# A change to a kernel

A Trainium2 kernel in Tile for eight cores. Each change is traced through the code before it is run; then its result is given, and at the end why.

## The inputs

From the reference program:

~~~python
D_MODEL = 1024
BATCH = 1
SEQ = 512
DEPTH = 2
HEAD_DIM = 64
MIX_WIDTH = D_MODEL
N_HEADS_TOTAL = MIX_WIDTH // HEAD_DIM
N_HEADS_DIFF = N_HEADS_TOTAL // 4
N_HEADS_DIL = (N_HEADS_TOTAL - N_HEADS_DIFF) // 2
N_HEADS_NA = N_HEADS_TOTAL - N_HEADS_DIFF - N_HEADS_DIL
DIFF_QK_DIM = HEAD_DIM // 2
DIL_PATTERNS = ((128, 1), (512, 4), (2048, 16))
GRID_W = 64
NA_KH = 8
NA_KW = 16
D_FF = 2816
CONV_W = 3
ROPE_THETA = 10000.0
Q_BLOCK = 128
EPS = 1e-6
NEG = -1e30
kernel_name = "hybrid_diff_dilated_neighborhood_encoder"
_drawn_inputs = setup_float32
def setup_float32(seed: int = 0) -> dict:
    key = jax.random.key(0)
    ks = jax.random.split(key, 16)
    D = D_MODEL
    def nrm(k, shape, s):
        return jax.random.normal(k, shape, jnp.float32) * s
    return {
        "x": nrm(ks[0], (BATCH, SEQ, D), 1.0),
        "c": nrm(ks[1], (BATCH, D), 1.0),
        "w_ada": nrm(ks[2], (DEPTH, D, 6 * D), 0.5 * D ** -0.5),
        "b_ada": nrm(ks[3], (DEPTH, 6 * D), 0.02),
        "g_attn": 1.0 + nrm(ks[4], (DEPTH, D), 0.02),
        "w_in": nrm(ks[5], (DEPTH, D, 3 * MIX_WIDTH), D ** -0.5),
        "diff_lambda": nrm(ks[6], (DEPTH, 4, DIFF_QK_DIM), 0.1),
        "diff_subln": 1.0 + nrm(ks[7], (DEPTH, HEAD_DIM), 0.02),
        "na_rpb": nrm(ks[8], (DEPTH, N_HEADS_NA, 2 * NA_KH - 1, 2 * NA_KW - 1), 0.1),
        "w_out": nrm(ks[9], (DEPTH, MIX_WIDTH, D), MIX_WIDTH ** -0.5),
        "g_ffn": 1.0 + nrm(ks[10], (DEPTH, D), 0.02),
        "w_up": nrm(ks[11], (DEPTH, D, 2 * D_FF), D ** -0.5),
        "conv_w": nrm(ks[12], (DEPTH, CONV_W, D_FF), CONV_W ** -0.5),
        "conv_b": nrm(ks[13], (DEPTH, D_FF), 0.02),
        "w_down": nrm(ks[14], (DEPTH, D_FF, D), D_FF ** -0.5),
        "g_final": 1.0 + nrm(ks[15], (D,), 0.02),
    }
def setup_float32(seed=0):
    import zlib
    import numpy as np
    out = dict(_drawn_inputs(seed))
    spreads = {}
    factors = {'g_attn': 8.0,
     'diff_lambda': 8.0,
     'diff_subln': 8.0,
     'na_rpb': 8.0,
     'g_ffn': 6.884,
     'conv_b': 8.0,
     'g_final': 2.849}
    for name, (base, spread) in spreads.items():
        noise = np.random.default_rng([zlib.crc32(name.encode()), seed]).standard_normal(out[name].shape)
        drawn = base * np.exp(spread * noise) if base else spread * noise
        out[name] = __import__('jax').numpy.asarray(drawn.astype(out[name].dtype))
    for name, factor in factors.items():
        out[name] = (out[name] * factor).astype(out[name].dtype)
    return out
def setup_inputs():
    return {k: jnp.asarray(v).astype(jnp.bfloat16) for k, v in setup_float32(0).items()}
~~~

## The kernel

This version passes the check below. Parts that the changes do not touch are left out, as marked.

~~~python
import math
import numpy as np
import concourse.bass as bass
from concourse import mybir
BF = mybir.dt.bfloat16
F16 = mybir.dt.float16
F32 = mybir.dt.float32
ALU = mybir.AluOpType
ACT = mybir.ActivationFunctionType
AX = mybir.AxisListType
NEG = -1e30
GROUPS = [list(range(8))]
EPS = 1e-6
FL = 1088
P_A = ((0, 240), (240, 512))
P_B = ((0, 256), (256, 512))
P_D = ((0, 240), (240, 512))
# ... lines 18 to 77 left out
def kernel(tc, ins, outs):
# ... lines 79 to 81 left out
    it = nc.inline_tensor
# ... lines 83 to 91 left out
    with contextlib.ExitStack() as st:
# ... lines 93 to 95 left out
        pt = st.enter_context(tc.psum_pool(name="pt", bufs=2))
        scr = [nc.dram_tensor(f"toep{l}", (2, 8, FL), BF, kind="Internal") for l in range(2)]
        def T(shape, dt, name, tag=None):
            return wp.tile(shape, dt, name=name, tag=tag or name)
        def W(shape, dt, tag, bufs=None):
            return wk.tile(shape, dt, tag=tag, name=tag, bufs=bufs)
        def mm(tag="mm"):
            return ps.tile([128, 512], F32, tag=tag, name=tag)
        wada = [[None] * 6 for l in range(2)]
        def load_ada(l, i, q=sp):
            src = ins["w_ada"][l].rearrange("(p j) (s e f) -> p j s e f", j=8, s=6, e=8)
            wada[l][i] = wp.tile([128, 8, 128], BF, name=f"wada{l}{i}", tag="wada", bufs=8)
# ... lines 108 to 113 left out
        ident = T([128, 128], F32, "ident")
# ... lines 115 to 135 left out
        CHS = ((0, 128), (128, 128), (256, 96))
        win = [T([128, 8, 384], BF, f"win{l}") for l in range(2)]
        def load_win(l, which=(2, 3, 0, 1, 4, 5)):
            src = ins["w_in"][l].rearrange("(r p) f -> p r f", p=128)
            qa, qb = 64 * pid, 64 * pid + 768 * hiB
            offs = (qa + 1792 * hiA, 768 + qb, 256 + qa + 1920 * hiA, 1152 + qb, 512 + qa + 2048 * hiA, 1536 + qb)
# ... lines 142 to 152 stand in the diff
        toep = [T([128, 2, 896], BF, f"toep{l}") for l in range(2)]
        def scr_toep(l):
# ... lines 155 to 159 left out
        def load_toep(l):
            for sl in range(2):
                row = scr[l][sl, bass.ds(pid, 1), :]
                sp.dma_start(out=toep[l][:, sl], in_=bass.AP(row.tensor, row.offset + 1, [[1, 128], [1, 896]]))
        scr_toep(0)
        sp.dma_start(out=cmT[:], in_=d_cm[bass.ds(pid, 1)].rearrange("e p s f -> p (e s) f"))
# ... lines 166 to 193 left out
        ones_f = T([128, 128], F32, "ones_f")
        dve.memset(ones_f[:], 1.0)
        mhalf = T([128, 8], F32, "mhalf")
# ... lines 197 to 200 left out
        cs = T([128, 2, 8], F16, "cs")
# ... lines 202 to 204 left out
        dve.tensor_tensor(cs[:, 1], csf[:], cs[:, 0], ALU.subtract)
        id16, idb = T([128, 128], F16, "id16"), T([128, 128], BF, "idb")
        dve.tensor_copy(idb[:], ident[:])
        dve.tensor_copy(id16[:], ident[:])
        vc = T([128, 32], F32, "vc")
        def vec_cols():
            p = pt.tile([128, 4, 128], BF, tag="tp", name="tpv")
            pe.transpose(p[:, 0, 0:14], vec[0:14], idb[0:14, 0:14])
            dve.tensor_copy(vc[:, 0:14], p[:, 0, 0:14])
        xT = T([128, 8, 512], BF, "xT")
        ms0, rcol0, rms0 = T([128, 4], F32, "ms0"), T([128, 4], F32, "rcol0"), T([128, 4], F32, "rms0")
        def x_sq(t):
            xsq = W([128, 1024], BF, "xsq", 1)
            act.activation(xsq[:], x_n[:, t], ACT.Square, accum_out=ms0[:, t:t + 1])
        def x_tr(t):
            p = pt.tile([128, 8, 128], BF, tag="tp", name="tpx")
            for r in range(8):
                pe.transpose(p[:, r], x_n[:, t, 128 * r:128 * r + 128], idb[:])
            if t == 3:
                act.activation(xT[:, 0:4, 128 * t:128 * t + 128], p[:, 0:4], ACT.Copy)
                dve.tensor_copy(xT[:, 4:8, 128 * t:128 * t + 128], p[:, 4:8])
            else:
# ... lines 227 to 244 stand in the diff
            with tc.collective(replica_groups=GROUPS, shared_outs=[d[:] for d in dst], sems=len(dst), stream=stream) as cc:
                for d, s, p_, sem in zip(dst, src, pat, cc.sems):
                    n = cc.remote_dma_broadcast_einops(d[:], s[:], remote_sem=sem, repeat=p_)
                    cc.wait_inc(sem, n, acquire=[d[:]])
# ... lines 249 to 255 stand in the diff
        gather([m0g], [m0], [AG], "s0")
        x_tr(1)
# ... lines 258 to 286 stand in the diff
            pe.transpose(p[:, 0, 0:17], vec[0:17], idb[0:17, 0:17])
            for k, (o, n) in enumerate(CHS):
                pe.transpose(p[0:n, 1, 8 * k:8 * k + 8], cvec[:, o:o + n], idb[0:8, 0:8])
            dve.tensor_copy(vc[:, 14:17], p[:, 0, 14:17])
# ... lines 291 to 296 stand in the diff
                pool.tensor_tensor(pr[:, 0], dlam[:, l, 0:32], dlam[:, l, 32:64], ALU.mult)
                pool.tensor_tensor(pr[:, 1], dlam[:, l, 64:96], dlam[:, l, 96:128], ALU.mult)
                sm = W([128, 2], F32, "lsm")
                dve.tensor_reduce(sm[:], pr[:], AX.X, ALU.add)
                ex = W([128, 2], F32, "lex")
                act.activation(ex[:], sm[:], ACT.Exp)
                df = W([128, 1], F32, "ldf")
                dve.scalar_tensor_tensor(df[:], ex[:, 1:2], -lam_init, ex[:, 0:1], ALU.add, ALU.subtract)
                dve.tensor_tensor(lamn[:, l:l + 1], df[:], isd, ALU.mult)
                g1 = W([128, 64], F32, "lg1")
                pool.tensor_scalar(g1[:], subl[:, l], 1.0 - lam_init, -1.0, ALU.mult, ALU.add)
                pool.tensor_scalar(gv[:, l], g1[:], isd, 1.0, ALU.mult, ALU.add)
            p = pt.tile([128, 4, 128], BF, tag="tp", name="tpo")
            for t in range(4):
                pe.transpose(p[:, t], xo[:, t], idb[:])
# ... lines 312 to 350 stand in the diff
                pe.matmul(b[:, 0:384], lhsT=sh(r).to_broadcast([128, 128]), rhs=win[l][:, r], start=r == 0, stop=r == 7)
            o = T([128, 384], F16, f"bqkv{l}", "bqkv")
            act.activation(o[:], b[:, 0:384], ACT.Copy)
            return o
        def rope(l, q, s0, s1, dst):
# ... lines 356 to 363 stand in the diff
            dve.tensor_tensor(vT[:, s0:s1], vq[:, s0:s1], rb, ALU.mult)
        def v_tiles(v):
            tp = pt.tile([128, 4, 128], F16, tag="tp", name="tpvt")
# ... lines 367 to 428 stand in the diff
            nm = f"{l}{kind}{s0}"
            gi = 0 if kind == "a" else 1
            y = T([128, n], F16, "y" + nm, f"y{kind}{s0}")
            dve.tensor_scalar(y[:], X[:, s0:s1], gsc[l][:, gi:gi + 1], None, ALU.mult)
            yg, sg = T([128, 8, n], F16, "yg" + nm, f"yg{s0}" if kind == "f" else ("og0" if s0 == 0 else "og1")), T([128, 8, nt], F32, "sg" + nm, f"sg{kind}{s0}")
            gather([yg], [y], [AG], stream)
            sq = W([128, 272], BF, "xsq1")
            act.activation(sq[:, 0:n], X[:, s0:s1], ACT.Square)
            def stats():
                q = mm()
                s_ = T([128, nt], F32, "ss" + nm, f"ss{kind}{s0}")
# ... lines 440 to 442 left out
                for j in range(nt):
                    m = min(128, n - 128 * j)
                    pe.matmul(q[0:m, j:j + 1], lhsT=sq[:, 128 * j:128 * j + m], rhs=ones_b[:, 0:1], start=True, stop=True)
                dve.tensor_copy(s_[:, 0:nf], q[:, 0:nf])
                if n % 128:
                    dve.tensor_copy(s_[0:n % 128, nf:nt], q[0:n % 128, nf:nt])
                gather([sg], [s_], [AG], stream + "s")
            return yg, sg, stats
        def norm_cols(sg, n, rms):
            nt = (n + 127) // 128
            ms, rc = W([128, 4], F32, "msr", 3), W([128, 4], F32, "rcs", 3)
            dve.tensor_reduce(ms[:, 0:nt], sg[:].rearrange("p r t -> p t r"), AX.X, ALU.add)
            dve.tensor_scalar(ms[:, 0:nt], ms[:, 0:nt], EPS, None, ALU.add)
            pool.tensor_tensor(rc[:, 0:nt], ms[:, 0:nt], mhalf[:, 0:nt], ALU.pow)
            dg_ = W([128, 3, 128], F16, "dg16", 2)
            for j in range(nt):
                dve.tensor_scalar(dg_[:, j], id16[:], rc[:, j:j + 1], None, ALU.mult)
            dr = None
            if rms:
                rm = W([128, 4], F32, "rmr", 3)
                dve.tensor_tensor(rm[:, 0:nt], ms[:, 0:nt], rc[:, 0:nt], ALU.mult)
                dr = W([128, 3, 128], F16, "drm", 2)
                for j in range(nt):
                    dve.tensor_scalar(dr[:, j], id16[:], rm[:, j:j + 1], None, ALU.mult)
            return dg_, dr
        def norm_rows(dg_, n):
            b = mm()
            for j in range(0, n, 128):
                m = min(128, n - j)
                pe.matmul(b[:, j:j + m], lhsT=ones_h[:], rhs=dg_[:, j // 128, 0:m], start=True, stop=True)
            rb = W([128, 272], F32, "rb", 2)
            act.activation(rb[:, 0:n], b[:, 0:n], ACT.Copy)
            return rb
        def finish_send(i, s0, s1, cuts, stream):
            n = s1 - s0
            nt = len(cuts)
            xg = W([128, 272], F32, "xgf", 2)
            dve.tensor_scalar(xg[:, 0:n], X[:, s0:s1], vc[:, 16:17], None, ALU.mult)
            xq = W([128, 272], BF, "xsq1")
            act.activation(xq[:, 0:n], X[:, s0:s1], ACT.Square)
            q, q2 = mm(), mm()
            fs32 = T([128, nt, 66], F32, f"fs{i}")
            fs = fs32[:].bitcast(F16)
            dve.memset(fs32[:], 0.0)
            for k, (a, b) in enumerate(cuts):
                a, b = a - s0, b - s0
                pe.transpose(q[0:b - a, 128 * k:128 * k + 128], xg[:, a:b], ident[:])
                pe.matmul(q2[0:b - a, k:k + 1], lhsT=xq[:, a:b], rhs=ones_b[:, 0:1], start=True, stop=True)
            for k, (a, b) in enumerate(cuts):
                m = b - a
                if k % 2:
                    act.activation(fs[0:m, k, 0:128], q[0:m, 128 * k:128 * k + 128], ACT.Copy)
                else:
# ... lines 496 to 511 stand in the diff
                if k % 2:
                    act.activation(ot[0:m], fh[0:m, :, k, 0:128], ACT.Copy, scale=rf[0:m, k:k + 1])
                else:
                    dve.tensor_scalar(ot[0:m], fh[0:m, :, k, 0:128], rf[0:m, k:k + 1], None, ALU.mult)
                (sp, act)[k % 2].dma_start(out=outs[0][0, a:b, :], in_=ot[0:m].rearrange("p r f -> p (r f)"))
        pend = None
        vT = T([128, 512], F16, "vT")
        for l in range(2):
            v = T([128, 4, 128], F16, f"v{l}", "v")
            qs = [T([128, 512], F16, f"qs{l}{u}", f"qs{u}") for u in range(3)]
            if l == 0:
                sh0 = T([128, 8, 1], F16, "sh0")
                dve.tensor_copy(sh0[:], m0g[:, :, 1:2])
                wh = T([128, 8, 384], F16, "wh")
                wl = T([128, 8, 256], F16, "wl")
                def w_split(i):
                    cs_ = slice(128 * i, 128 * i + 128)
                    for r in range(8):
                        if r == 0 and i == 1:
                            dve.tensor_scalar(wh[:, r, cs_], win[0][:, r, cs_], m0g[:, r, 0:1], None, ALU.mult)
                        else:
                            act.activation(wh[:, r, cs_], win[0][:, r, cs_], ACT.Copy, scale=m0g[:, r, 0:1])
                        if i < 2:
                            dve.scalar_tensor_tensor(wl[:, r, cs_], win[0][:, r, cs_], m0g[:, r, 0:1], wh[:, r, cs_], ALU.mult, ALU.subtract)
                def proj(i):
                    q = mm()
# ... lines 538 to 540 left out
                            pe.matmul(q[:], lhsT=wl[:, r, 128 * i:128 * i + 128], rhs=xT[:, r], start=False, stop=False)
# ... lines 542 to 555 stand in the diff
                dve.tensor_tensor(toep[0][:], toep[0][:], cmT[:], ALU.add)
                kr, qr = mm(), mm()
                rope(0, kp, 0, 512, kr)
# ... lines 559 to 570 stand in the diff
                bb = qkv_bias(1, lambda r: shg[:, r, 1:2])
                pq = [mm() for i in range(3)]
                k16 = T([128, 512], F16, "k16", "kst0")
                kst = [k16, k16]
# ... lines 575 to 602 stand in the diff
            og = [None, None]
            yc = [None, None]
            def send_o(h):
                og[h] = T([128, 8, 256], F16, f"og{l}{h}", f"og{h}")
                gather([og[h]], [oT[h]], [AG], f"b{h}")
            def out_proj(h):
                s0, s1 = P_B[h]
                q = mm()
                for r in range(8):
                    pe.matmul(q[:, 0:256], lhsT=wout[l][:, r], rhs=og[h][:, r], start=r == 0, stop=r == 7)
                dve.scalar_tensor_tensor(X[:, s0:s1], q[:, 0:256], mod[l][:, 2:3], X[:, s0:s1], ALU.mult, ALU.add)
                yc[h] = norm_send(l, "f", s0, s1, f"c{h}")
            u = T([128, 3, 512], F16, f"u{l}", "u")
            a = T([128, 3, 512], F16, f"a{l}", "a")
            def up_mm(h, ks):
                s0, s1 = P_B[h]
                yg = yc[h][0]
                qq = []
                for k in ks:
                    o, m = CHS[k]
                    for s in range(2):
                        q = mm()
                        for r in range(8):
                            pe.matmul(q[0:m, 0:256], lhsT=wup[l][:, r, s, o:o + m], rhs=yg[:, r], start=r == 0, stop=r == 7)
                        qq.append((q, k, s))
                return qq
            def up_ev(h, qq, rb):
                s0, s1 = P_B[h]
                for q, k, s in qq:
                    m = CHS[k][1]
                    dst = g[0:m, k, 1 + s0:1 + s1] if s == 0 else u[0:m, k, s0:s1]
                    dve.tensor_tensor(dst, q[0:m, 0:256], rb[0:m, 0:256], ALU.mult)
            def glu(h, ks=(0, 1, 2)):
                d0, d1 = P_D[h]
                nd = d1 - d0
                for k in ks:
                    o, m = CHS[k]
                    z = mm()
                    for j in range(3):
                        pe.matmul(z[0:m, 0:nd], lhsT=cd[0:m, 3 * k + j, 0:m], rhs=g[0:m, k, d0 + j:d1 + j], start=j == 0, stop=j == 2)
                    t_ = W([128, 272], F32, "tz", 3)
                    act.activation(t_[0:m, 0:nd], z[0:m, 0:nd], ACT.Tanh, bias=cb[0:m, k:k + 1])
# ... lines 645 to 651 stand in the diff
                dp = T([128, 8, nd], F16, f"dp{l}{h}", ("wl", "wh")[h])
                for j in range(8):
                    q = mm()
                    for k, (o, m) in enumerate(CHS):
                        pe.matmul(q[:, 0:nd], lhsT=wdn[l][0:m, k, 128 * j:128 * j + 128], rhs=a[0:m, k, d0:d1], start=k == 0, stop=k == 2)
                    if j % 2:
                        act.activation(dp[:, j], q[:, 0:nd], ACT.Copy)
                    else:
                        dve.tensor_copy(dp[:, j], q[:, 0:nd])
                dg = T([128, 8, nd], F16, f"dg{l}{h}", ("dg0", "xT")[h])
                with tc.collective(replica_groups=GROUPS, shared_outs=[dg[:]], sems=1, stream=f"d{h}") as cc:
                    (sem,) = cc.sems
                    k = cc.remote_dma_broadcast_einops(dg[:], dp[:], remote_sem=sem, rearrange="R p S f -> S p R f")
                    cc.wait_inc(sem, k, acquire=[dg[:]])
                return dg
            def absorb(h, dg, l=l):
                d0, d1 = P_D[h]
                nd = d1 - d0
                q = mm()
                for r in range(8):
                    pe.matmul(q[:, 0:nd], lhsT=id16[:], rhs=dg[:, r], start=r == 0, stop=r == 7)
                dve.scalar_tensor_tensor(X[:, d0:d1], q[:, 0:nd], mod[l][:, 5:6], X[:, d0:d1], ALU.mult, ALU.add)
                if l == 0:
                    yg, sg, stats = norm_send(1, "a", d0, d1, f"a{h}")
# ... lines 676 to 733 stand in the diff
            else:
                finish_recv(r0)
                finish_recv(absorb(1, dg1))
~~~

## The check

Each version is built for the chip and then run in the instruction-level simulator with its race detector on. The run must end, and the outputs must be finite and agree with the reference within bounds. A version can fail by a data race, a semaphore race, a deadlock, NaN or inf, wrong values, a read of memory that it has not written, or a refusal by the build. The simulator fills memory that was never written with NaN and refuses most reads of bytes that still belong to an earlier tile. Tile gives a tile its slot at its first write; tiles of one tag take their slots in the order in which the code first writes them, while other ready work may be reordered; a deadlock over slots is found when the kernel is built.

## Change 1, to the kernel above

~~~diff
--- before.py
+++ after.py
@@ -142,11 +142,10 @@
             for i in which:
                 o = nc.s_assert_within(offs[i], 0, 3008, skip_runtime_bounds_check_because="pid is in range(8), so every head offset lies in w_in")
                 sp.dma_start(out=win[l][:, :, 64 * i:64 * i + 64], in_=src[:, :, bass.ds(o, 64)])
-        load_win(0, (2, 3, 0, 1))
+        load_win(0)
         tabT = T([128, 1156], F32, "tabT")
         sp.dma_start(out=tabT[:], in_=d_tab[bass.ds(pid, 1)].rearrange("e p f -> p (e f)"))
         cosT, sinT, rotT, mskT = tabT[:, 0:512], tabT[:, 512:1024], tabT[:, 1024:1152], tabT[:, 1152:1156]
-        load_win(0, (4, 5))
         anti = T([128, 128], BF, "anti")
         sp.dma_start(out=anti[:], in_=d_anti[:, :])
         cmT = T([128, 2, 896], BF, "cmT")
@@ -227,18 +226,20 @@
                 dve.tensor_copy(xT[:, :, 128 * t:128 * t + 128], p[:])
         mod = [T([128, 6], F32, f"mod{l}") for l in range(2)]
         gsc = [T([128, 2], F32, f"gsc{l}") for l in range(2)]
-        def ada(l, chunks, before=None):
+        def ada(l, c0, c1, before=None):
             a = mm()
             if before:
                 before()
-            for n_, i in enumerate(chunks):
+            n = c1 - c0
+            for i in range(c1 - 1, c0 - 1, -1):
                 for j in range(8):
-                    pe.matmul(a[:, 2 * n_:2 * n_ + 2], lhsT=wada[l][i][:, j], rhs=cs[:, :, j], start=j == 0, stop=j == 7)
-            s2 = W([128, 12], F32, "ada2", 2)
-            dve.tensor_copy(s2[:, 0:2 * len(chunks)], a[:, 0:2 * len(chunks)])
-            for n_, i in enumerate(chunks):
-                dve.scalar_tensor_tensor(mod[l][:, i:i + 1], s2[:, 2 * n_:2 * n_ + 1], vc[:, 6 * l + i:6 * l + i + 1], s2[:, 2 * n_ + 1:2 * n_ + 2], ALU.add, ALU.add)
-                if i in (1, 4):
+                    pe.matmul(a[:, 2 * (i - c0):2 * (i - c0) + 2], lhsT=wada[l][i][:, j], rhs=cs[:, :, j], start=j == 0, stop=j == 7)
+            s2 = W([128, 6], F32, "ada2", 2)
+            av = a[:, 0:2 * n].rearrange("p (n t) -> p n t", t=2)
+            dve.tensor_tensor(s2[:, 0:n], av[:, :, 0], vc[:, 6 * l + c0:6 * l + c1], ALU.add)
+            dve.tensor_tensor(mod[l][:, c0:c1], av[:, :, 1], s2[:, 0:n], ALU.add)
+            for i in (1, 4):
+                if c0 <= i < c1:
                     k = 0 if i == 1 else 1
                     dve.scalar_tensor_tensor(gsc[l][:, k:k + 1], mod[l][:, i:i + 1], 1.0, vc[:, 12 + 2 * k + l:13 + 2 * k + l], ALU.add, ALU.mult)
         def gather(dst, src, pat, stream):
@@ -249,7 +250,7 @@
         AG = "R p f -> S p R f"
         x_tr(0)
         x_sq(0)
-        ada(0, (1, 0), vec_cols)
+        ada(0, 0, 2, vec_cols)
         m0, m0g = T([128, 2], F32, "m0"), T([128, 8, 2], F32, "m0g")
         dve.tensor_copy(m0[:, 0:1], gsc[0][:, 0:1])
         dve.tensor_copy(m0[:, 1:2], mod[0][:, 0:1])
@@ -258,29 +259,38 @@
         x_sq(1)
         x_tr(2)
         x_sq(2)
+        x_tr(3)
         x_sq(3)
-        x_tr(3)
-        dve.tensor_scalar(ms0[:], ms0[:], 1.0 / 1024, EPS, ALU.mult, ALU.add)
-        pool.tensor_tensor(rcol0[:], ms0[:], mhalf[:, 0:4], ALU.pow)
-        dve.tensor_tensor(rms0[:], ms0[:], rcol0[:], ALU.mult)
         rstd0 = T([128, 512], F32, "rstd0")
         drms0 = T([128, 4, 128], F16, "drms0")
-        rp0 = mm()
-        for t in range(4):
-            dg_ = W([128, 128], F32, "dg32")
-            dve.tensor_scalar(dg_[:], ident[:], rcol0[:, t:t + 1], None, ALU.mult)
-            pe.matmul(rp0[:, 128 * t:128 * t + 128], lhsT=ones_f[:], rhs=dg_[:], start=True, stop=True)
-            dve.tensor_scalar(drms0[:, t], id16[:], rms0[:, t:t + 1], None, ALU.mult)
-        act.activation(rstd0[:], rp0[:], ACT.Copy)
         cosr, sinr = T([128, 512], F32, "cosr"), T([128, 512], F32, "sinr")
-        pool.tensor_tensor(cosr[:], cosT, rstd0[:], ALU.mult)
-        pool.tensor_tensor(sinr[:], sinT, rstd0[:], ALU.mult)
         rot16 = T([128, 128], F16, "rot16")
-        dve.tensor_copy(rot16[:], rotT)
+        def x_norms():
+            dve.tensor_scalar(ms0[:], ms0[:], 1.0 / 1024, EPS, ALU.mult, ALU.add)
+            pool.tensor_tensor(rcol0[:], ms0[:], mhalf[:, 0:4], ALU.pow)
+        def x_norms2():
+            dve.tensor_tensor(rms0[:], ms0[:], rcol0[:], ALU.mult)
+            rp0 = mm()
+            for t in range(4):
+                dg_ = W([128, 128], F32, "dg32")
+                dve.tensor_scalar(dg_[:], ident[:], rcol0[:, t:t + 1], None, ALU.mult)
+                pe.matmul(rp0[:, 128 * t:128 * t + 128], lhsT=ones_f[:], rhs=dg_[:], start=True, stop=True)
+                dve.tensor_scalar(drms0[:, t], id16[:], rms0[:, t:t + 1], None, ALU.mult)
+            act.activation(rstd0[:], rp0[:], ACT.Copy)
+            pool.tensor_tensor(cosr[:], cosT, rstd0[:], ALU.mult)
+            pool.tensor_tensor(sinr[:], sinT, rstd0[:], ALU.mult)
+            dve.tensor_copy(rot16[:], rotT)
         lamn, gv = T([128, 2], F32, "lamn"), T([128, 2, 64], F32, "gv")
         isd = mskT[:, 3:4]
         mexp = T([128, 1], F32, "mexp")
         cwc = T([128, 3, 8], F32, "cwc")
+        pool.memset(cwc[:], 0.0)
+        wsum = T([128, 2, 3], F32, "wsum")
+        cdd = [T([128, 9, 128], F16, f"cd{l}") for l in range(2)]
+        def conv_diag(l):
+            for k in range(3):
+                for j in range(3):
+                    pool.tensor_scalar(cdd[l][:, 3 * k + j, :], id16[:], cwc[:, k, 3 * l + j:3 * l + j + 1], None, ALU.mult)
         X = T([128, 512], F32, "X")
         def small_consts():
             p = pt.tile([128, 4, 128], BF, tag="tp", name="tpv2")
@@ -291,6 +301,8 @@
             for k, (o, n) in enumerate(CHS):
                 dve.tensor_scalar(cwc[0:n, k], p[0:n, 1, 8 * k:8 * k + 8], 0.5, None, ALU.mult)
             dve.tensor_scalar(mexp[:], isd, -0.5, None, ALU.mult)
+            for l in range(2):
+                dve.tensor_reduce(wsum[:, l], cwc[:, :, 3 * l:3 * l + 3], AX.X, ALU.add)
             for l in range(2):
                 lam_init = 0.8 - 0.6 * math.exp(-0.3 * l)
                 pr = W([128, 2, 32], F32, "lpr")
@@ -312,39 +324,34 @@
             act.activation(X[:], p[:].rearrange("p a b -> p (a b)"), ACT.Copy)
         shg = T([128, 8, 3], F16, "shg")
         def late_mods_a():
-            ada(0, (2, 4, 3, 5))
+            ada(0, 2, 6)
             for i in (3, 4, 2, 5):
                 load_ada(1, i)
         def late_mods_b():
-            ada(1, (0, 1, 3, 4, 2, 5))
+            ada(1, 0, 6)
             shs = T([128, 3], F16, "shs")
             dve.tensor_copy(shs[:, 0:1], mod[0][:, 3:4])
             dve.tensor_copy(shs[:, 1:2], mod[1][:, 0:1])
             dve.tensor_copy(shs[:, 2:3], mod[1][:, 3:4])
             gather([shg], [shs], [AG], "s0")
         def ffn_bias(l):
+            bgu = T([128, 2, 3], F32, f"bgu{l}")
+            cb = T([128, 3], F32, f"cb{l}")
+            g = T([128, 3, 514], F16, f"g{l}", "g")
+            pool.memset(bgu[:], 0.0)
             b = mm()
             for s in range(2):
                 for k, (o, n) in enumerate(CHS):
                     for r in range(8):
                         pe.matmul(b[0:n, 3 * s + k:3 * s + k + 1], lhsT=wup[l][:, r, s, o:o + n], rhs=shg[:, r, 2 * l:2 * l + 1], start=r == 0, stop=r == 7)
-            bgu = T([128, 6], F32, f"bgu{l}")
-            nbg = T([128, 3], F32, f"nbg{l}")
-            cb = T([128, 3], F32, f"cb{l}")
-            cd = T([128, 9, 128], F16, f"cd{l}", "cd")
-            g = T([128, 3, 514], F16, f"g{l}", "g")
-            for k, (o, n) in enumerate(CHS):
-                dve.tensor_copy(bgu[0:n, k:k + 1], b[0:n, k:k + 1])
-                dve.tensor_copy(bgu[0:n, 3 + k:4 + k], b[0:n, 3 + k:4 + k])
-                dve.tensor_scalar(nbg[0:n, k:k + 1], bgu[0:n, k:k + 1], -1.0, None, ALU.mult)
-                dve.tensor_copy(g[0:n, k, 0:1], nbg[0:n, k:k + 1])
-                dve.tensor_copy(g[0:n, k, 513:514], nbg[0:n, k:k + 1])
-                ws = W([128, 1], F32, "wsum", 3)
-                dve.tensor_reduce(ws[0:n], cwc[0:n, k, 3 * l:3 * l + 3], AX.X, ALU.add)
-                dve.scalar_tensor_tensor(cb[0:n, k:k + 1], ws[0:n], bgu[0:n, k:k + 1], cwc[0:n, k, 6 + l:7 + l], ALU.mult, ALU.add)
-                for j in range(3):
-                    act.activation(cd[0:n, 3 * k + j, :], id16[0:n], ACT.Copy, scale=cwc[0:n, k, 3 * l + j:3 * l + j + 1])
-            return bgu, cb, cd, g
+            bv_ = b[:, 0:6].rearrange("p (s k) -> p s k", s=2)
+            dve.tensor_copy(bgu[:, :, 0:2], bv_[:, :, 0:2])
+            dve.tensor_copy(bgu[0:96, :, 2:3], bv_[0:96, :, 2:3])
+            for e in (0, 513):
+                dve.tensor_scalar(g[:, :, e], bgu[:, 0], -1.0, None, ALU.mult)
+            dve.tensor_tensor(cb[:], wsum[:, l], bgu[:, 0], ALU.mult)
+            dve.tensor_tensor(cb[:], cb[:], cwc[:, :, 6 + l], ALU.add)
+            return bgu, cb, cdd[l], g
         def qkv_bias(l, sh):
             b = mm()
             for r in range(8):
@@ -356,8 +363,9 @@
             n = s1 - s0
             dt = F32 if l == 0 else F16
             t1, t2 = W([128, 512], dt, "t1"), W([128, 512], dt, "t2")
-            dve.tensor_tensor(t1[:, 0:n], q[:, s0:s1], cosr[:, s0:s1], ALU.mult)
-            dve.tensor_tensor(t2[:, 0:n], q[:, s0:s1], sinr[:, s0:s1], ALU.mult)
+            co, si = (cosr, sinr) if l == 0 else (cosT, sinT)
+            dve.tensor_tensor(t1[:, 0:n], q[:, s0:s1], co[:, s0:s1], ALU.mult)
+            dve.tensor_tensor(t2[:, 0:n], q[:, s0:s1], si[:, s0:s1], ALU.mult)
             pe.matmul(dst[:, s0:s1], lhsT=(ident if l == 0 else id16)[:], rhs=t1[:, 0:n], start=True, stop=False)
             pe.matmul(dst[:, s0:s1], lhsT=rotT if l == 0 else rot16[:], rhs=t2[:, 0:n], start=False, stop=True)
         def vt(l, vq, rb, s0, s1):
@@ -367,62 +375,102 @@
             for k in range(4):
                 pe.transpose(tp[:, k], vT[:, 128 * k:128 * k + 128], id16[:])
             act.activation(v[:], tp[:], ACT.Copy)
-        def attn_a(l, t, kst, qs):
-            sl = slice(128 * t, 128 * t + 128)
-            bo = 384 - 128 * t
-            es = []
-            nm = W([128, 3], F32, "nm", 4)
-            sm = W([128, 3], F32, "sm", 4)
-            for u in range(3):
-                s = mm()
+        class Attn:
+            def __init__(self, l, kst, qs, v, oT):
+                self.l, self.kst, self.qs, self.v, self.oT = l, kst, qs, v, oT
+                self.s, self.e, self.nm, self.sm, self.rc, self.x = {}, {}, {}, {}, {}, {}
+            def S(self, t, u):
+                sl = slice(128 * t, 128 * t + 128)
+                bo = 384 - 128 * t
+                s = self.s[t, u] = mm()
                 slot = 0 if u < 2 else 1
                 if u != 1:
-                    pe.matmul(s[:], lhsT=anti[:], rhs=toep[l][:, slot, bo:bo + 512], start=True, stop=False)
-                pe.matmul(s[:], lhsT=qs[u][:, sl], rhs=kst[slot][:], start=u == 1, stop=True)
-                dve.tensor_reduce(nm[:, u:u + 1], s[:], AX.X, ALU.max, negate=True)
-                e = W([128, 512], F16, "e", 7)
-                act.activation(e[:], s[:], ACT.Exp, bias=nm[:, u:u + 1], accum_out=sm[:, u:u + 1])
-                es.append(e)
-            return es, sm
-        def attn_b(l, t, st_, v, oT, off):
-            es, sm = st_
-            sl = slice(128 * t - off, 128 * t - off + 128)
-            rc = W([128, 3], F32, "rc", 4)
-            dve.reciprocal(rc[:], sm[:])
-            d0, d1 = W([128, 128], F16, "d0", 3), W([128, 128], F16, "d1", 3)
-            dve.tensor_scalar(d0[:], id16[:], rc[:, 0:1], None, ALU.mult)
-            dve.tensor_scalar(d1[:], id16[:], rc[:, 1:2], lamn[:, l:l + 1], ALU.mult, ALU.mult)
-            tb = pt.tile([128, 4, 128], F16, tag="tp", name="tpb")
-            for k in range(4):
-                pe.transpose(tb[:, k], es[2][:, 128 * k:128 * k + 128], id16[:])
-            pB = W([128, 4, 128], F16, "pT", 4)
-            dve.tensor_copy(pB[:], tb[:])
-            ta = mm()
-            for k in range(4):
-                ks = slice(128 * k, 128 * k + 128)
-                pe.matmul(ta[:, ks], lhsT=es[0][:, ks], rhs=d0[:], start=True, stop=False)
-                pe.matmul(ta[:, ks], lhsT=es[1][:, ks], rhs=d1[:], start=False, stop=True)
-            pA = W([128, 4, 128], F16, "pT", 4)
-            act.activation(pA[:], ta[:].rearrange("p (a b) -> p a b", a=4), ACT.Copy)
-            o = mm()
-            for s, pT in ((1, pB), (0, pA)):
+                    pe.matmul(s[:], lhsT=anti[:], rhs=toep[self.l][:, slot, bo:bo + 512], start=True, stop=False)
+                pe.matmul(s[:], lhsT=self.qs[u][:, sl], rhs=self.kst[slot][:], start=u == 1, stop=True)
+            def M(self, t, u):
+                if u == 0:
+                    self.nm[t] = W([128, 3], F32, "nm", 4)
+                    self.sm[t] = W([128, 3], F32, "sm", 4)
+                dve.tensor_reduce(self.nm[t][:, u:u + 1], self.s[t, u][:], AX.X, ALU.max, negate=True)
+            def E(self, t, u):
+                e = self.e[t, u] = W([128, 512], F16, "e", 7)
+                act.activation(e[:], self.s[t, u][:], ACT.Exp, bias=self.nm[t][:, u:u + 1], accum_out=self.sm[t][:, u:u + 1])
+            def prep(self, t):
+                rc = self.rc[t] = W([128, 3], F32, "rc", 4)
+                dve.reciprocal(rc[:], self.sm[t][:])
+                d0, d1 = W([128, 128], F16, "d0", 3), W([128, 128], F16, "d1", 3)
+                dve.tensor_scalar(d0[:], id16[:], rc[:, 0:1], None, ALU.mult)
+                dve.tensor_scalar(d1[:], id16[:], rc[:, 1:2], lamn[:, self.l:self.l + 1], ALU.mult, ALU.mult)
+                self.x[t, "d"] = d0, d1
+            def TB(self, t):
+                tb = self.x[t, "tb"] = pt.tile([128, 4, 128], F16, tag="tp", name="tpb")
                 for k in range(4):
-                    pe.matmul(o[:, 64 * s:64 * s + 64], lhsT=pT[:, k], rhs=v[:, k, 64 * s:64 * s + 64], start=k == 0, stop=k == 3)
-            return o, rc, sl, oT
-        def attn_c(l, st_):
-            o, rc, sl, oT = st_
-            o16 = W([128, 128], F16, "o16", 2)
-            act.activation(o16[:, 64:128], o[:, 64:128], ACT.Copy, scale=rc[:, 2:3])
-            sq = W([128, 64], F32, "osq", 2)
-            ss = W([128, 1], F32, "oss", 2)
-            act.activation(sq[:], o[:, 0:64], ACT.Square, accum_out=ss[:])
-            f1 = W([128, 1], F32, "f1", 2)
-            dve.tensor_scalar(f1[:], ss[:], 1.0 / 64, EPS, ALU.mult, ALU.add)
-            pool.tensor_tensor(f1[:], f1[:], mexp[:], ALU.pow)
-            dve.scalar_tensor_tensor(o16[:, 0:64], o[:, 0:64], f1[:], gv[:, l], ALU.mult, ALU.mult)
-            tp = pt.tile([128, 4, 128], F16, tag="tp", name="tpo2")
-            pe.transpose(tp[:, 0], o16[:], id16[:])
-            act.activation(oT[:, sl], tp[:, 0], ACT.Copy)
+                    pe.transpose(tb[:, k], self.e[t, 2][:, 128 * k:128 * k + 128], id16[:])
+            def TA(self, t):
+                ta = self.x[t, "ta"] = pt.tile([128, 4, 128], F32, tag="tp", name="tpa")
+                d0, d1 = self.x[t, "d"]
+                for k in range(4):
+                    ks = slice(128 * k, 128 * k + 128)
+                    pe.matmul(ta[:, k], lhsT=self.e[t, 0][:, ks], rhs=d0[:], start=True, stop=False)
+                    pe.matmul(ta[:, k], lhsT=self.e[t, 1][:, ks], rhs=d1[:], start=False, stop=True)
+            def pB(self, t):
+                p = self.x[t, "pB"] = W([128, 4, 128], F16, "pT", 4)
+                dve.tensor_copy(p[:], self.x[t, "tb"][:])
+            def pA(self, t):
+                p = self.x[t, "pA"] = W([128, 4, 128], F16, "pT", 4)
+                act.activation(p[:], self.x[t, "ta"][:], ACT.Copy)
+            def PV(self, t):
+                o = self.x[t, "o"] = mm()
+                for s, pT in ((1, self.x[t, "pB"]), (0, self.x[t, "pA"])):
+                    for k in range(4):
+                        pe.matmul(o[:, 64 * s:64 * s + 64], lhsT=pT[:, k], rhs=self.v[:, k, 64 * s:64 * s + 64], start=k == 0, stop=k == 3)
+            def c1(self, t):
+                o = self.x[t, "o"]
+                o16 = self.x[t, "o16"] = W([128, 128], F16, "o16", 3)
+                sq = W([128, 64], F32, "osq", 2)
+                ss = W([128, 1], F32, "oss", 3)
+                act.activation(sq[:], o[:, 0:64], ACT.Square, accum_out=ss[:])
+                act.activation(o16[:, 64:128], o[:, 64:128], ACT.Copy, scale=self.rc[t][:, 2:3])
+                f1 = self.x[t, "f1"] = W([128, 1], F32, "f1", 3)
+                dve.tensor_scalar(f1[:], ss[:], 1.0 / 64, EPS, ALU.mult, ALU.add)
+                pool.tensor_tensor(f1[:], f1[:], mexp[:], ALU.pow)
+            def c2(self, t):
+                o, o16 = self.x[t, "o"], self.x[t, "o16"]
+                dve.scalar_tensor_tensor(o16[:, 0:64], o[:, 0:64], self.x[t, "f1"][:], gv[:, self.l], ALU.mult, ALU.mult)
+                tp = pt.tile([128, 4, 128], F16, tag="tp", name="tpo2")
+                pe.transpose(tp[:, 0], o16[:], id16[:])
+                act.activation(self.oT[t // 2][:, 128 * (t % 2):128 * (t % 2) + 128], tp[:, 0], ACT.Copy)
+            def it(self, t, mid=None):
+                if t == 0:
+                    for u in range(3):
+                        self.S(0, u)
+                if t < 3:
+                    self.S(t + 1, 0)
+                self.M(t, 0)
+                self.E(t, 0)
+                if t >= 1:
+                    self.prep(t - 1)
+                    self.TB(t - 1)
+                    self.TA(t - 1)
+                if t >= 2:
+                    self.c2(t - 2)
+                if mid:
+                    mid()
+                self.M(t, 1)
+                self.E(t, 1)
+                if t >= 1:
+                    self.pB(t - 1)
+                    self.pA(t - 1)
+                if t < 3:
+                    self.S(t + 1, 1)
+                self.M(t, 2)
+                if t >= 1:
+                    self.PV(t - 1)
+                self.E(t, 2)
+                if t < 3:
+                    self.S(t + 1, 2)
+                if t >= 1:
+                    self.c1(t - 1)
         def norm_send(l, kind, s0, s1, stream):
             n = s1 - s0
             nt = (n + 127) // 128
@@ -496,16 +544,17 @@
                     dve.tensor_copy(fs[0:m, k, 0:128], q[0:m, 128 * k:128 * k + 128])
                 dve.tensor_copy(fs32[0:m, k, 64:65], q2[0:m, k:k + 1])
             fg32 = T([128, 8, nt * 66], F32, f"fg{i}", ("yg0", "yg256")[i])
-            gather([fg32], [fs32[:].rearrange("p a b -> p (a b)")], [AG], stream)
-            return fg32, nt, cuts
+            mx = max(b - a for a, b in cuts)
+            gather([fg32[0:mx]], [fs32[0:mx].rearrange("p a b -> p (a b)")], [AG], stream)
+            return fg32, nt, cuts, mx
         def finish_recv(st_):
-            fg32, nt, cuts = st_
+            fg32, nt, cuts, mx = st_
             fv = fg32[:].rearrange("p r (t f) -> p r t f", t=nt)
             fh = fg32[:].bitcast(F16).rearrange("p r (t f) -> p r t f", t=nt)
             rf, ssf = W([128, 3], F32, "rf", 2), W([128, 3], F32, "ssf", 2)
-            dve.tensor_reduce(ssf[:, 0:nt], fv[:, :, :, 64].rearrange("p r t -> p t r"), AX.X, ALU.add)
-            dve.tensor_scalar(ssf[:, 0:nt], ssf[:, 0:nt], EPS, None, ALU.add)
-            pool.tensor_tensor(rf[:, 0:nt], ssf[:, 0:nt], mhalf[:, 0:nt], ALU.pow)
+            dve.tensor_reduce(ssf[0:mx, 0:nt], fv[0:mx, :, :, 64].rearrange("p r t -> p t r"), AX.X, ALU.add)
+            dve.tensor_scalar(ssf[0:mx, 0:nt], ssf[0:mx, 0:nt], EPS, None, ALU.add)
+            pool.tensor_tensor(rf[0:mx, 0:nt], ssf[0:mx, 0:nt], mhalf[0:mx, 0:nt], ALU.pow)
             for k, (a, b) in enumerate(cuts):
                 m = b - a
                 ot = W([128, 8, 128], BF, "ot", 3)
@@ -542,14 +591,17 @@
                     pe.matmul(q[:], lhsT=bb[:, 128 * i:128 * i + 128], rhs=drms0[:].rearrange("p a b -> p (a b)"), start=False, stop=True)
                     return q
                 kst = [T([128, 512], F16, f"kst{l}{s}", f"kst{s}") for s in range(2)]
+                def q_rope(s0, s1):
+                    rope(0, qp, s0, s1, qr)
                 def q_piece(s0, s1):
-                    rope(0, qp, s0, s1, qr)
                     for u in range(3):
                         a_, b_ = (slice(0, 64), slice(64, 128)) if u < 2 else (slice(64, 128), slice(0, 64))
-                        dve.tensor_scalar(qs[u][a_, s0:s1], qr[a_, s0:s1], mskT[a_, u:u + 1], None, ALU.mult)
-                        act.activation(qs[u][b_, s0:s1], qr[a_, s0:s1], ACT.Copy, scale=mskT[a_, u:u + 1])
+                        act.activation(qs[u][a_, s0:s1], qr[a_, s0:s1], ACT.Copy, scale=mskT[a_, u:u + 1])
+                        dve.tensor_copy(qs[u][b_, s0:s1], qs[u][a_, s0:s1])
                 w_split(1)
+                x_norms()
                 bb = qkv_bias(0, lambda r: sh0[:, r])
+                x_norms2()
                 kp = proj(1)
                 w_split(0)
                 qp = proj(0)
@@ -559,12 +611,16 @@
                 w_split(2)
                 act.activation(kst[0][0:64], kr[0:64], ACT.Copy)
                 act.activation(kst[1][64:128], kr[64:128], ACT.Copy)
+                q_rope(*P_B[0])
                 dve.tensor_tensor(kst[0][64:128], kr[0:64], kst[0][0:64], ALU.subtract)
                 dve.tensor_tensor(kst[1][0:64], kr[64:128], kst[1][64:128], ALU.subtract)
                 q_piece(*P_B[0])
                 vp = proj(2)
                 vt(0, vp, rstd0[:], 0, 512)
+                small_consts()
+                conv_diag(0)
                 def heads_rest():
+                    q_rope(*P_B[1])
                     v_tiles(v)
                     q_piece(*P_B[1])
             else:
@@ -575,28 +631,27 @@
                 for h_, (s0, s1) in enumerate(P_A):
                     yg, sg = pend[h_]
                     n = s1 - s0
-                    dg_, dr = norm_cols(sg, n, True)
-                    for i in (1, 0, 2):
+                    for i in (2, 1, 0):
                         for r in range(8):
                             pe.matmul(pq[i][:, s0:s1], lhsT=win[1][:, r, 128 * i:128 * i + 128], rhs=yg[:, r], start=r == 0, stop=False)
-                    rb = norm_rows(dg_, n)
-                    pool.tensor_tensor(cosr[:, s0:s1], cosT[:, s0:s1], rb[:, 0:n], ALU.mult)
-                    pool.tensor_tensor(sinr[:, s0:s1], sinT[:, s0:s1], rb[:, 0:n], ALU.mult)
+                    if h_ == 0:
+                        absorb1()
+                    dg_, dr = norm_cols(sg, n, True)
                     for i in (1, 0, 2):
                         for j in range(0, n, 128):
                             m = min(128, n - j)
                             pe.matmul(pq[i][:, s0 + j:s0 + j + m], lhsT=bb[:, 128 * i:128 * i + 128], rhs=dr[:, j // 128, 0:m], start=False, stop=j + 128 >= n)
+                    rb = norm_rows(dg_, n)
                     kr = mm()
                     rope(1, pq[1], s0, s1, kr)
-                    act.activation(k16[:, s0:s1], kr[:, s0:s1], ACT.Copy)
                     qr = mm()
                     rope(1, pq[0], s0, s1, qr)
-                    dve.tensor_scalar(qs[0][:, s0:s1], qr[:, s0:s1], mskT[:, 0:1], None, ALU.mult)
-                    act.activation(qs[1][:, s0:s1], qr[:, s0:s1], ACT.Copy, scale=mskT[:, 1:2])
-                    dve.tensor_scalar(qs[2][:, s0:s1], qr[:, s0:s1], mskT[:, 2:3], None, ALU.mult)
+                    dve.tensor_tensor(k16[:, s0:s1], kr[:, s0:s1], rb[:, 0:n], ALU.mult)
+                    qt = W([128, 272], F16, "qt", 1)
+                    dve.tensor_tensor(qt[:, 0:n], qr[:, s0:s1], rb[:, 0:n], ALU.mult)
+                    for u in range(3):
+                        dve.tensor_scalar(qs[u][:, s0:s1], qt[:, 0:n], mskT[:, u:u + 1], None, ALU.mult)
                     vt(1, pq[2], rb[:, 0:n], s0, s1)
-                    if h_ == 0:
-                        absorb1()
                 def heads_rest():
                     v_tiles(v)
             oT = [T([128, 256], F16, f"oT{l}{h}", f"oT{h}") for h in range(2)]
@@ -645,7 +700,7 @@
                     zc = W([128, 272], F32, "zc", 3)
                     act.activation(zc[0:m, 0:nd], z[0:m, 0:nd], ACT.Identity, bias=cb[0:m, k:k + 1])
                     dve.scalar_tensor_tensor(t_[0:m, 0:nd], t_[0:m, 0:nd], 1.0, zc[0:m, 0:nd], ALU.add, ALU.mult)
-                    dve.scalar_tensor_tensor(a[0:m, k, d0:d1], u[0:m, k, d0:d1], bgu[0:m, 3 + k:4 + k], t_[0:m, 0:nd], ALU.add, ALU.mult)
+                    dve.scalar_tensor_tensor(a[0:m, k, d0:d1], u[0:m, k, d0:d1], bgu[0:m, 1, k:k + 1], t_[0:m, 0:nd], ALU.add, ALU.mult)
             def down(h):
                 d0, d1 = P_D[h]
                 nd = d1 - d0
@@ -676,58 +731,68 @@
                     stats()
                     return yg, sg
                 return finish_send(h, d0, d1, F_CUTS[h], f"f{h}")
-            a0 = attn_a(l, 0, kst, qs)
-            if l == 0:
-                small_consts()
+            at = Attn(l, kst, qs, v, oT)
+            at.it(0)
             heads_rest()
-            a1 = attn_a(l, 1, kst, qs)
-            b0 = attn_b(l, 0, a0, v, oT[0], 0)
+            at.it(1)
+            at.it(2)
             if l == 0:
                 late_mods_a()
-            a2 = attn_a(l, 2, kst, qs)
-            attn_c(l, b0)
-            b1 = attn_b(l, 1, a1, v, oT[0], 0)
-            a3 = attn_a(l, 3, kst, qs)
-            attn_c(l, b1)
-            send_o(0)
-            b2 = attn_b(l, 2, a2, v, oT[1], 256)
+            else:
+                fb = ffn_bias(l)
+            at.it(3, lambda: send_o(0))
+            at.prep(3)
+            at.TB(3)
+            at.TA(3)
+            at.c2(2)
+            at.pB(3)
+            at.pA(3)
+            out_proj(0)
+            at.PV(3)
+            at.c1(3)
+            yc[0][2]()
             if l == 0:
                 late_mods_b()
-            attn_c(l, b2)
-            b3 = attn_b(l, 3, a3, v, oT[1], 256)
-            out_proj(0)
-            attn_c(l, b3)
+            at.c2(3)
             send_o(1)
-            yc[0][2]()
-            bgu, cb, cd, g = ffn_bias(l)
+            q0 = up_mm(0, (0,))
+            dg_, _ = norm_cols(yc[0][1], 256, False)
+            rb = norm_rows(dg_, 256)
+            if l == 0:
+                fb = ffn_bias(l)
+            bgu, cb, cd, g = fb
+            up_ev(0, q0, rb)
+            q1 = up_mm(0, (1,))
+            out_proj(1)
             if l == 0:
                 load_win(1)
                 scr_toep(1)
                 load_toep(1)
-                dve.tensor_tensor(toep[1][:], toep[1][:], cmT[:], ALU.add)
-            q0 = up_mm(0, (0,))
-            dg_, _ = norm_cols(yc[0][1], 256, False)
-            rb = norm_rows(dg_, 256)
-            up_ev(0, q0, rb)
-            q0 = up_mm(0, (1,))
-            out_proj(1)
-            up_ev(0, q0, rb)
-            q0 = up_mm(0, (2,))
+            up_ev(0, q1, rb)
+            glu(0, (0,))
+            q2 = up_mm(0, (2,))
             yc[1][2]()
-            up_ev(0, q0, rb)
-            glu(0)
+            up_ev(0, q2, rb)
+            glu(0, (1,))
             q0 = up_mm(1, (0,))
+            glu(0, (2,))
             dg_, _ = norm_cols(yc[1][1], 256, False)
+            dg0 = down(0)
             rb = norm_rows(dg_, 256)
             up_ev(1, q0, rb)
-            dg0 = down(0)
-            up_ev(1, up_mm(1, (1,)), rb)
-            up_ev(1, up_mm(1, (2,)), rb)
-            glu(1)
+            q1 = up_mm(1, (1,))
+            glu(1, (0,))
+            up_ev(1, q1, rb)
+            q2 = up_mm(1, (2,))
+            glu(1, (1,))
+            up_ev(1, q2, rb)
             r0 = absorb(0, dg0)
+            glu(1, (2,))
             dg1 = down(1)
             if l == 0:
                 load_rest(1)
+                conv_diag(1)
+                dve.tensor_tensor(toep[1][:], toep[1][:], cmT[:], ALU.add)
                 pend = [r0, None]
                 def absorb1(dg1=dg1, absorb=absorb):
                     pend[1] = absorb(1, dg1)
~~~

### Trace

1. The diff, hunk by hunk.
- `load_win(0)`: one call, six column blocks, same order.
- `ada`: a range c0..c1, PSUM bank `a`, `s2` [128,6], vectorised evacuation.
- Startup: `x_norms`, `x_norms2`; `cwc` memset; new `wsum`, `cdd`, `conv_diag`.
- `ffn_bias`: `bgu` [128,2,3], memset and wide copies; tag `cd` is gone.
- `rope`: layer 1 reads `cosT`/`sinT`.
- `Attn` class: tags e, pT, o16, oss, f1; `ta` moves from `mm` to `pt` tag "tp".
- `finish_send`/`finish_recv`: only rows 0:mx.
- Layer 0 `q_rope`/`q_piece` split; layer 1 applies `rb` after rope; `absorb1` is earlier; new `qt`.
- Main body: new order of attention, FFN, loads and `conv_diag`.

2. `ada(0, 0, 2)`: i = 1, then 0; columns 2:4, then 0:2, each group closed before the next start=True. A start clears written-bits of the bank, not data, so finished columns survive. `av[:, :, 0]` is [128,2], plus `vc[:, 0:2]`; the second half is added from `av[:, :, 1]`. Each DVE op has one PSUM input. For `ada(1, 0, 6)` the bias is `vc[:, 6:12]`, matching the old index 6*l+i. `gsc` reads vc column 12+2k+l: 12 and 13 come from `vec_cols`, 14 and 15 from `small_consts`, which precedes `late_mods_a`. Closed.

3. Does anything read `cwc` or `cdd` unwritten? `pool.memset(cwc[:], 0.0)` precedes the `cwc[0:n, k]` writes; rows 96..127 of k=2 stay zero. `wsum[:, l]` reduces [128,3,3] to [128,3] in F32. `conv_diag` runs on pool with SBUF operands only, after `small_consts` for layer 0 and at layer 0's end for layer 1. Closed by the memset.

4. `ffn_bias`: `bv_[:, :, 0:2]` covers matmul outputs with n=128; k=2 is read only on 0:96, which the matmul wrote. The rest of `bgu` is the pool memset. `g[:, :, e]` gets [128,3] from `bgu[:, 0]`. `cb` = wsum*bgu + cwc[6+l], the old formula. `glu` reads `bgu[0:m, 1, k:k+1]`, the old column 3+k. In layer 1 it runs after `it(2)`: `wup[1]` is issued by `load_rest(1)`, `shg` was gathered in layer 0, and the slot of `g` frees after layer 0's `glu`. Closed.

5. Layer 0 ordering. `q_rope(0,256)` precedes `q_piece(0,256)`. `it(0)` reads `qs` columns 0:128 and, through S(1,u), 128:256: both written. `heads_rest` then writes columns 256:512 and `v` before `it(1)` calls S(2,0) and PV(0). `q_piece`: ACT writes half a_, and DVE copies it into b_; the old code gave b_ the same product qr[a_]*mskT[a_]. A single-input copy across partitions is not the two-input quadrant case. Good.

6. The tp ring, 2 slots, in `it(2)`: TB(1) and TA(1) take both, then `c2(0)` wants a third for `tpo2`. Can this cycle? The tb slot frees after `pB(1)`, a DVE copy coming after M(2,1). M(2,1) needs S(2,1), issued in `it(1)`. pB needs TB only. The ACT copy into `oT` may stand before `pA(1)`, so ta frees later, but `tpo2` needs only tb's slot. Chain: TB, pB, tpo2, oT copy, pA; no return edge. At the tail, TB(3), TA(3), `c2(2)`, `pB(3)` has the same shape. `ta` is 4*128*4 = 2048 B, one bank, the size `tpx` already has. No deadlock.

7. mm slots: the pool line is left out; pt has 2 of 8 banks, so at most 6 remain. Layer 0 `it(0)`: qp, qr, S(0,0..2), S(1,0) = 6. S(1,1) comes after E(0,1), S(1,2) after E(0,2). In `it(t)`: S(t,0..2), S(t+1,0), o(t-2), at most 5. Layer 1 projection: pq×3, then `absorb1`'s q and stats' q, then rb's bank, kr, qr: at most 6. These would fit six. The same peak stood before, with qp and qr alive through the first attention tile.

8. W rings: e has 7; at TA(t-1) three old plus one new are live. pT 4, two per t. o16 3: c1(t-1) to c2(t-1), at most 2. rc, nm and sm 4: two live. d0/d1 3. Fits.

9. oT: c2(0) in `it(2)`, c2(1) in `it(3)` ahead of `mid`, so `send_o(0)` follows both halves. c2(2) and c2(3) precede `send_o(1)`. `out_proj(0)` follows `late_mods_a`, which writes mod column 2. Right.

10. Layer 1 scaling: q = W·y + bias*rms, and rope is linear per token column, so multiplying by `rb` afterwards is equivalent; k and q each get one factor, v gets it in `vt`. Could F16 t1/t2 overflow unnormalised? yg is F16 already, and weights have scale D^-0.5, so q stays about the size of y, far below 65504 for a residual of tens. `pq` groups: h_=0 starts, gets its bias pieces, closes; h_=1's start=True follows, with `absorb1` on other banks. `pend[1]` is set in trip 0, read in trip 1. `absorb` keeps l=0 by default argument.

11. FFN order. `glu(0,(k,))` reads g columns up to 241, token 240, inside the first half, after `up_ev(0,...)` of the same k. `glu(1,(k,))` reads 240:514 after `up_ev(1,...)` of k and the 513 column. `down(h)` follows all three. `rb` of half 1 takes the second of two slots. `toep[1]` add precedes layer 1's S. In order.

12. Finish: `fs32` is zeroed, rows 0:mx sent, rows 0:mx read; each cut reads `fh[0:m]`, m ≤ mx. The values of F_CUTS are left out, but mx is their maximum. No unwritten row is read.

13. Space: cdd adds one 2304 B tile, o16 256 B, qt 544 B, the rest small; the total cannot be formed.

14. No fault stands. The riskiest new access is `tpo2` as third user of the two tp slots while tb and ta are held; `dve.tensor_copy(p[:], self.x[t, "tb"][:])`, independent of it, closes it. Residual risk: unseen space total and partial-row gather. The forecast is a pass.

Verdict before the run: it passes the check (chance of passing: 80 in 100).

### Result

The version passed the check.

## Why change 1 passed

A near version read memory that it had not written, or went out of bounds:

~~~text
concourse.bass_interp.WorkerFailure: Worker process crashed during simulation: 2 (exit code 1), 5 (exit code 1), 6 (exit code 1), 7 (exit code 1), 8 (exit code 1)
Worker 2 raised RuntimeError: Attempt to read data for sbuf tensor fg0_2259 (id: 348) accessed memory that's potentially conflicting with
- yg1f0_1919 (line 99, id: 311)
(The other workers' errors are in this exception's `raised`, and on stderr.)
~~~

From that version to this one:

~~~diff
--- before.py
+++ after.py
@@ -547,13 +547,13 @@
             mx = max(b - a for a, b in cuts)
             gather([fg32[0:mx]], [fs32[0:mx].rearrange("p a b -> p (a b)")], [AG], stream)
-            return fg32, nt, cuts
+            return fg32, nt, cuts, mx
         def finish_recv(st_):
-            fg32, nt, cuts = st_
+            fg32, nt, cuts, mx = st_
             fv = fg32[:].rearrange("p r (t f) -> p r t f", t=nt)
             fh = fg32[:].bitcast(F16).rearrange("p r (t f) -> p r t f", t=nt)
             rf, ssf = W([128, 3], F32, "rf", 2), W([128, 3], F32, "ssf", 2)
-            dve.tensor_reduce(ssf[:, 0:nt], fv[:, :, :, 64].rearrange("p r t -> p t r"), AX.X, ALU.add)
-            dve.tensor_scalar(ssf[:, 0:nt], ssf[:, 0:nt], EPS, None, ALU.add)
-            pool.tensor_tensor(rf[:, 0:nt], ssf[:, 0:nt], mhalf[:, 0:nt], ALU.pow)
+            dve.tensor_reduce(ssf[0:mx, 0:nt], fv[0:mx, :, :, 64].rearrange("p r t -> p t r"), AX.X, ALU.add)
+            dve.tensor_scalar(ssf[0:mx, 0:nt], ssf[0:mx, 0:nt], EPS, None, ALU.add)
+            pool.tensor_tensor(rf[0:mx, 0:nt], ssf[0:mx, 0:nt], mhalf[0:mx, 0:nt], ALU.pow)
             for k, (a, b) in enumerate(cuts):
                 m = b - a
~~~

The sharpest risk is the narrowed final gather. `gather([fg32[0:mx]], ...)` fills only rows 0 to mx of `fg32`, and `fg32` takes tag `("yg0", "yg256")[i]`. The feed-forward gather's `yg` uses the same tags, `f"yg{s0}"` with s0 0 or 256. Rows from mx upward in the reused slot therefore still hold the earlier tile's bytes.

The near version already sent only 0:mx, but `finish_recv` still reduced over `fv[:, :, :, 64]`, all 128 partitions. Its message names exactly this pair: a read of `fg0_2259` conflicting with `yg1f0_1919`, the layer 1 `yg` on tag `yg0`. F_CUTS is left out, so that mx is below 128 for i = 0 is inferred from the failure.

In this version `finish_send` returns `mx`, and the reduce, the EPS add and the power all use `[0:mx]`. The later reads `fh[0:m]` and `rf[0:m]` have m at most mx, since `mx = max(b - a for a, b in cuts)`. Before the change, `gather([fg32], ...)` filled every row, so the full-height read was covered. The rule, that bytes of an earlier tile may not be read, comes from the message and the check.

On a chip. No chip run of this version is shown, and a pass in the simulator leaves that open.

The trace in hindsight. The forecast was right. Step 12 decided it: rows 0:mx sent, rows 0:mx read, m at most mx. It did not note that `fg32` reuses the slot of `yg`, and step 14 ranked `tpo2` as the riskiest access instead.

Step 7 is false in "The same peak stood before": the old `attn_a` for t = 0 reduced and exponentiated each score before it wrote the next, so beside qp and qr it held at most its three scores, five tiles at most; the new `it(0)` writes three scores and `S(1, 0)` before any is read, which makes six.

Steps 7 and 13 rested on the left-out pool lines, step 4 on the left-out `load_rest`, and step 10 guessed magnitudes. The result settles the doubts on space, slots and the partial-row gather for the check.

To carry over. When a transfer into a tile that shares a tag is narrowed to fewer partitions, and nothing else writes the remaining rows of that tile, check that every later read of that tile is narrowed to the same rows, because the remaining rows belong to the slot's earlier tile.
